# A change to a kernel

A Trainium2 kernel in raw Bass. Each change is traced through the code before it is run; then its result is given, and at the end why.

## The inputs

From the reference program:

~~~python
D_MODEL = 1024
BATCH = 1
SEQ = 256
DEPTH = 1
CHUNK = 64
RWKV_HEAD_DIM = 64
RWKV_WIDTH = D_MODEL
RWKV_HEADS = RWKV_WIDTH // RWKV_HEAD_DIM
CONV_WIDTH = D_MODEL
CONV_KERNEL = 31
DECAY_LORA = D_MODEL // 16
A_LORA = D_MODEL // 16
V_LORA = D_MODEL // 32
G_LORA = D_MODEL // 8
D_FF = -(-8 * D_MODEL // (3 * 256)) * 256
N_IN_COLS = 3 * RWKV_WIDTH + 2 * CONV_WIDTH + 2 * D_MODEL
RMS_EPS = 1e-6
LN_EPS = 1e-5
GN_EPS = 64e-5
DEPTH_2 = 2
N_MIXERS = 2
N_SSD = (DEPTH_2 + 1) // 2
N_FOX = DEPTH_2 // 2
EPS = 1e-6
SSD_EXPAND = 2
SSD_D_INNER = SSD_EXPAND * D_MODEL
SSD_HEAD_DIM = 64
SSD_HEADS = SSD_D_INNER // SSD_HEAD_DIM
SSD_GROUPS = 4
SSD_HPG = SSD_HEADS // SSD_GROUPS
SSD_STATE = 128
SSD_CONV = 4
SSD_CHUNK = 128
SSD_CONV_DIM = SSD_D_INNER + 2 * SSD_GROUPS * SSD_STATE
SSD_IN_DIM = SSD_D_INNER + SSD_CONV_DIM + SSD_HEADS
FOX_HEAD_DIM = 64
FOX_HEADS = D_MODEL // FOX_HEAD_DIM
FOX_D = FOX_HEADS * FOX_HEAD_DIM
FOX_IN_DIM = 4 * FOX_D + FOX_HEADS
def setup_inputs(seed=0):
    out = dict(first_inputs(seed))
    for name, value in second_inputs(seed + 1).items():
        if name != "x":
            out[name + "_2"] = value
    return out
def setup_inputs(seed=0):
    import zlib
    import numpy as np
    out = dict(_drawn_inputs(seed))
    spreads = {}
    factors = {'decay_w1': 4.08,
     'decay_w2': 4.126,
     'k_k': 2.744,
     'gn_b': 8.0,
     'conv_b': 4.208,
     'conv_ln_b': 8.0,
     'mix_norm_g_2': 6.533,
     'ffn_norm_g_2': 8.0,
     'ssd_conv_b_2': 7.052,
     'ssd_d_2': 145.309,
     'ssd_norm_g_2': 8.0,
     'fox_b_f_2': 12.407,
     'fox_q_norm_g_2': 88.845,
     'fox_k_norm_g_2': 34.262,
     'ffn_conv_b_2': 8.0,
     'final_norm_g_2': 22.673}
    for name, (base, spread) in spreads.items():
        noise = np.random.default_rng([zlib.crc32(name.encode()), seed]).standard_normal(out[name].shape)
        drawn = base * np.exp(spread * noise) if base else spread * noise
        out[name] = __import__('jax').numpy.asarray(drawn.astype(out[name].dtype))
    for name, factor in factors.items():
        out[name] = (out[name] * factor).astype(out[name].dtype)
    return out
~~~

## The kernel

This version passes the check below. Parts that the changes do not touch are left out, as marked.

~~~python
import itertools
from contextlib import ExitStack
import concourse.bass as bass
from concourse import mybir
F32 = mybir.dt.float32
F32R = mybir.dt.float32r
ALU = mybir.AluOpType
ACT = mybir.ActivationFunctionType
AX_X = mybir.AxisListType.X
P = 128
T = 256
D = 1024
KC = D // P
FF = 2816
FC = FF // P
UNIT_COLS = 512
M_PER_UNIT = UNIT_COLS // P
# ... lines 18 to 23 left out
CONV_TAPS, PE_PAIRS = 31, 2
SSD_INNER, SSD_HEADS, SSD_GROUPS, SSD_TAPS = 2048, 32, 4, 4
SSD_Z, SSD_XBC = SSD_INNER // P, (SSD_INNER + 2 * SSD_GROUPS * P) // P
# ... lines 27 to 30 left out
    def __init__(self, name, sources, nkc, k_split=1, dmas=(1, 1), by_k=False):
        self.name, self.sources, self.nkc, self.k_split, self.dmas, self.by_k = name, sources, nkc, k_split, dmas, by_k
# ... lines 33 to 51 left out
def build(nc, a, out):
    ctx = ExitStack()
    with ctx:
        sems = {}
        def sem(name):
            if name not in sems:
                sems[name] = ctx.enter_context(nc.semaphore(name))
            return sems[name]
        def sb(name, shape, dt=F32):
            return ctx.enter_context(nc.sbuf_tensor(name, shape, dt))
        raw = [sb(f"raw{i}", [P, KC, UNIT_COLS]) for i in range(2)]
        w_hi = [sb(f"w_hi{i}", [P, KC, P], F32R) for i in range(M_PER_UNIT)]
        w_lo = [sb(f"w_lo{i}", [P, KC, P], F32R) for i in range(M_PER_UNIT)]
        x_res = sb("x_res", [P, KC, T])
        x_hi_base = nc.sbuf_base
        x_hi = sb("x_hi", [P, KC, T], F32R)
        x_lo = sb("x_lo", [P, KC, T], F32R)
        sub_base = nc.sbuf_base
        sub = sb("sub", [P, 12, T])
        arena_base = nc.sbuf_base
        pj = sb("pj", [P, 96, T])
        ident = sb("ident", [P, P])
        ones = sb("ones", [P, P])
        blk = sb("blk", [P, P])
        tri = sb("tri", [P, P])
# ... lines 77 to 82 left out
        rstd = sb("rstd", [P, T])
# ... lines 84 to 86 left out
        heads_col = sb("heads_col", [SSD_HEADS, 4])
        fox_g = sb("fox_g", [P, 4])
        keep = sb("keep", [P, 4 * KC])
        d_skip = sb("d_skip", [P, SSD_Z])
        d_rows = sb("d_rows", [P, SSD_HEADS])
# ... lines 92 to 156 left out
        z_t, xbc, y_ssd = pj[:, 0:16, :], pj[:, 16:40, :], pj[:, 40:56, :]
        x_gain = pj[:, 40:48, :]
        xdt = pj[:, 56:72, :].rearrange("p a b -> p (a b)").rearrange("p (c f) -> p c f", c=2)
        x_hi_plain = nc.alloc_sbuf_tensor_at("x_hi_plain", [P, KC * T], F32, offset=x_hi_base)
        x_lo_plain = nc.alloc_sbuf_tensor_at("x_lo_plain", [P, KC * T], F32, offset=x_hi_base + KC * T * 4)
        xdt_end = x_lo_plain[:, :]
        NATT = 6
        att = [pj[:, t:t + 2, :].rearrange("p a b -> p (a b)").rearrange("p (h l) -> p h l", l=P) for t in (80, 82, 72, 74, 76, 78)]
        cbm = pj[:, 84:88, :].rearrange("p a b -> p (a b)").rearrange("p (c g l) -> p c g l", c=2, g=SSD_GROUPS)
        st_ssd = pj[:, 88:96, :].rearrange("p a b -> p (a b)")
        conv_in = [sub[:, i, :] for i in range(4)]
        dt_z, dt_e, dt, acs = (sub[0:SSD_HEADS, i, :] for i in (8, 9, 10, 11))
        tok_heads = sb("tok_heads", [P, 5, SSD_HEADS])
        da_end = small[:, 0:P]
# ... lines 171 to 177 stand in the diff
        yz_lo = nc.alloc_sbuf_tensor_at("yz_lo", [P, SSD_Z, T], F32R, offset=arena_base + 16 * T * 4)
        q_t, k_t, v_t, gate_t = (pj[:, 8 * i:8 * i + 8, :] for i in range(4))
        o_fox = v_t
        o_hi, o_lo = act_hi[:, 0:KC, :], act_hi[:, KC:2 * KC, :]
        fox_tmp = pj[:, 32:40, :]
# ... lines 183 to 203 left out
        pb = [ctx.enter_context(nc.psum_tensor(f"pb{i}", [P, 512], F32)) for i in range(8)]
# ... lines 205 to 209 left out
        acs_dram = nc.dram_tensor("acs_dram", [3, SSD_HEADS, P], F32, kind="Internal").ap()
        sub_in = nc.dram_tensor("sub_in", [P, RWKV_HEADS * T // 4], F32, kind="Internal").ap()
        bonus_dram = nc.dram_tensor("bonus_dram", [RWKV_HEADS, T], F32, kind="Internal").ap()
# ... lines 213 to 215 left out
        def cols(ap, first):
            v = ap.rearrange("(k p) n -> p k n", p=P)
            return lambda u: [(c, v[:, :, bass.ds(first + UNIT_COLS * u + c.start, HALF)]) for c in halves]
# ... lines 219 to 221 left out
        def k_split(ap, nkc, parts):
# ... lines 223 to 238 left out
        L = {}
        order = []
        def layer(name, sources, nkc, **kw):
            L[name] = Layer(name, sources, nkc, **kw)
            order.append(L[name])
# ... lines 244 to 249 left out
        layer("v", cols(w_in, 2 * D), [KC] * 2)
        layer("ug", cols(w_in, 3 * D), [KC] * 4)
        layer("z", cols(w_in, 5 * D), [KC] * 4)
        layer("conv_out", cols(a["w_conv_out"][0], 0), [KC] * 2)
        layer("rwkv_out", cols(a["w_rwkv_out"][0], 0), [KC] * 2)
        layer("w_out", cols(a["w_out"][0], 0), [KC] * 2)
# ... lines 256 to 262 stand in the diff
        layer("fox_qk", cols(a["fox_w_in_2"][0], 0), [KC] * 4)
        layer("fox_v", k_halves(a["fox_w_in_2"][0][:, 2 * D:3 * D], [KC], 1), [KC] * 2, by_k=True)
        layer("fox_g", cols(a["fox_w_in_2"][0], 3 * D), [KC] * 2)
        layer("fox_out", cols(a["fox_w_out_2"][0], 0), [KC] * 2)
        layer("up2", gate_up(up2[1][:, 0:FF], up2[1][:, FF:2 * FF]), [KC] * 11)
# ... lines 268 to 273 stand in the diff
            ly.landed, ly.free = ([], []), ([], [])
            for u in range(len(ly)):
                s = unit % 2
                for half in range(2):
# ... lines 278 to 284 stand in the diff
                item += M_PER_UNIT
                if u % ly.k_split == ly.k_split - 1:
                    evac += M_PER_UNIT
# ... lines 288 to 294 stand in the diff
                with eng.Fori(lead // 2, lead // 2 + pairs) as i:
                    for p in range(2):
                        body(2 * i + p, p, False)
            for u in range(lead + 2 * pairs if pairs else 0, n):
# ... lines 299 to 301 left out
        BANKS = M_PER_UNIT
# ... lines 303 to 307 left out
        def pe_layer(pe, ly, hi, lo, in_ready, in_base, hook=None, after_two=None, halfway=None, spread=None, before_last=None):
            def body(u, p, last):
# ... lines 310 to 317 left out
                        pe.wait_ge(sem("evac_done"), ly.evac0 + m + 1)
# ... lines 319 to 324 left out
                                pe.wait_ge(sem("w_lo_ready"), ly.item0 + m + 1)
# ... lines 326 to 331 left out
                if spread and isinstance(u, int) and u == 0:
# ... lines 333 to 339 left out
                        pe.wait_ge(sem("evac_done"), ly.evac0 + m + 1)
                        pe.wait_ge(sem("w_lo_ready"), ly.item0 + m + 1)
# ... lines 342 to 353 left out
                    for m in range(done):
                        if m == 2:
                            spread()
                        for k in (nk - 2, nk - 1):
                            mm = products(m, k)
# ... lines 359 to 364 stand in the diff
                        if before_last and isinstance(u, int) and (u, m, k) == (0, 0, nk - 1):
                            before_last()
                        if isinstance(u, int) and u < ly.k_split and m == 0:
                            pe.wait_ge(sem(in_ready), in_base + k0 + k + 1)
                        o = pb[m][:, 0:T]
                        pe.matmul(o, w_hi[m][:, k, :], hi[:, k0 + k, :], start=first and k == 0, stop=False)
# ... lines 371 to 391 left out
        def act_head(act, ly, u, p, m):
            s = (ly.u0 + p) % 2
            nk = ly.nkc[u] if isinstance(u, int) else KC
            if m % (M_PER_UNIT // 2) == 0:
                half = m // (M_PER_UNIT // 2)
                act.wait_ge(sem(f"landed{s}{half}"), nth(ly, u, p, ly.landed[half]))
            if ly.name == "lora_in" and m == 2:
                act.wait_ge(sem("lora_steps"), 5)
            act.wait_ge(sem("block_done"), ly.item0 + M_PER_UNIT * u + m + 1)
            act.activation(piece(ly, u, w_hi[m], nk, m), raw_piece(ly, u, s, nk, m), ACT.Copy).then_inc(sem("w_hi_ready"), 1)
# ... lines 402 to 407 stand in the diff
        SPREAD = ("up0", "ssd_z")
        BRANCH_ADDS, TREE_ADDS, TILE_ADDS = 4, 2, 6
# ... lines 410 to 428 left out
        def act_layer(act, ly, hook=None, lead=0, nxt=None, begin=None):
# ... lines 430 to 437 left out
        def dve_layer(dve, ly, out_block, hook=None, rest_last=False, nxt=None, begin=None, lead=0):
# ... lines 439 to 453 left out
        def par_col(name, i):
            c = col[name]
            return par[:, c + i:c + i + 1] if isinstance(i, int) else par[:, bass.ds(c + i, 1)]
# ... lines 457 to 461 left out
            def go(self, ins):
                ins.then_inc(self.sem, 1)
                self.n += 1
            def sync(self):
                self.eng.wait_ge(self.sem, self.n)
            def link(self, ins):
                self.go(ins)
                self.sync()
        X_BASE = {0: 0, 1: 4 * KC, 2: 5 * KC, 3: 6 * KC, 4: 7 * KC, "fox": 8 * KC, 5: 9 * KC}
# ... lines 471 to 496 left out
        def _(sp):
            sp.dma_start(x_tok, a["x"][0].rearrange("(c p) d -> p c d", p=P)).then_inc(sem("x_loaded"), 16)
            load_params(sp, range(1), "par_first", slice(0, PAR_SHARE))
            for ly in order:
                s0 = ly.u0 % 2
                def body(u, p, last):
                    s = (ly.u0 + p) % 2
                    nk = ly.nkc[u] if isinstance(u, int) else KC
                    for half in range(2):
                        parts = ly.sources(u)[half:half + 1] if ly.by_k else [x for x in ly.sources(u) if x[0].start // HALF == half]
                        if not parts:
                            continue
                        if not isinstance(u, int):
# ... lines 510 to 515 stand in the diff
                if ly.name == "down0":
                    sp.wait_ge(sem("w_lo_ready"), L["up0"].item1)
                    sp.dma_start(dt_w, a["ssd_w_in_2"][0].rearrange("(k p) n -> p k n", p=P)[:, :, 5120:5120 + SSD_HEADS]).then_inc(sem("dt_w_loaded"), 16)
                if ly.name == "down1":
                    sp.wait_ge(sem("w_lo_ready"), L["up1"].item1)
                    sp.dma_start(fox_w, a["fox_w_in_2"][0].rearrange("(k p) n -> p k n", p=P)[:, :, 4 * D:4 * D + FOX_HEADS]).then_inc(sem("small_loaded"), 16)
                if ly.name == "down2":
                    sp.dma_start(gain_last, a["final_norm_g_2"].rearrange("(a d) -> a d", a=1).broadcast_to([P, D])).then_inc(sem("small_loaded"), 16)
                if ly.name == "conv_out":
                    for i, name in enumerate(("ssd_dt_bias_2", "ssd_a_log_2")):
                        sp.dma_start(heads_col[:, i:i + 1], a[name][0].rearrange("(h a) -> h a", a=1)).then_inc(sem("small_loaded"), 16)
                    sp.dma_start(heads_col[0:FOX_HEADS, 2:3], a["fox_b_f_2"][0].rearrange("(h a) -> h a", a=1)).then_inc(sem("small_loaded"), 16)
                    for h in range(2):
                        for i, name in enumerate(("fox_q_norm_g_2", "fox_k_norm_g_2")):
                            sp.dma_start(fox_g[64 * h:64 * h + 64, i:i + 1], a[name][0].rearrange("(d a) -> d a", a=1)).then_inc(sem("small_loaded"), 16)
# ... lines 531 to 537 left out
                        sp.dma_start(w2[rows, D * i:D * i + D], a[n][0]).then_inc(sem("small_loaded"), 16)
                else:
                    units(sp, ly, body)
            for i in range(4):
                c, b = divmod(i, 2)
                half = slice(UNIT_COLS * b, UNIT_COLS * b + UNIT_COLS)
# ... lines 544 to 547 left out
        def _(pool):
# ... lines 549 to 580 left out
            def add(i, j):
# ... lines 582 to 603 left out
            for h in range(2):
                src = bonus_dram.rearrange("(a m h) t -> h a m t", a=1, h=2)[h]
# ... lines 606 to 614 left out
            def decay_piece(i):
                c, hq = divmod(i, 8)
                src = acs_dram[c].rearrange("(a h) l -> a (h l)", a=1)[:, 4 * P * hq:4 * P * hq + 4 * P]
# ... lines 618 to 624 left out
            pool.wait_ge(sem("abs_ready"), 1)
# ... lines 626 to 628 left out
            pool.wait_ge(sem("acs_ready"), 2)
            pool.dma_start(acs_dram[0:2].rearrange("c h l -> h c l"), acs.rearrange("h (c l) -> h c l", c=2)).then_inc(sem("sub_dma"), 16)
            pool.wait_ge(sem("sub_dma"), ACS_OUT)
            for i in range(NATT):
                decay_piece(i)
            pool.wait_ge(sem("da_ready"), 1)
            pool.dma_start(acs_dram[2], acs_exp).then_inc(sem("sub_dma"), 16)
            pool.wait_ge(sem("sub_dma"), ACS_OUT + 16)
# ... lines 637 to 643 stand in the diff
                if i - NATT + 2 < SSD_Z // 2:
                    skip_pair(i - NATT + 2)
# ... lines 646 to 650 left out
            pool.dma_start(key_bias[1].rearrange("p h k -> p (h k)"), flat.broadcast_to([P, FOX_HEADS * T])).then_inc(sem("sub_dma"), 16)
            pool.wait_ge(sem("sub_dma"), 176)
            for o, i in ((key_bias[0], key_bias[1][:, :, 0:P]), (key_bias[1][:, :, P:T], key_bias[1][:, :, P:T])):
                link(pool.affine_select(out=o, in_=i, compare_op=ALU.is_ge, fill=MASKED, base=0,
                                        pattern=[[0, FOX_HEADS], [-1, P]], channel_multiplier=1))
                pool.nop().then_inc(sem("key_bias_ready"), 1)
            silu_tiles(L["up2"], 2)
        @block.scalar
        def _(act):
# ... lines 660 to 689 left out
            def mix_keep(i, tiles):
                for k in tiles:
                    first = L["rk"].evac0 + KC * i if i < 2 else L["v"].evac0
                    act.wait_ge(sem("evac_done"), first + k + 1 + BANKS)
                    act.activation(slot((R, K, V)[i])[:, k, :], unmixed[i][:, k, :], ACT.Copy,
                                   scale=keep[:, KC * i + k:KC * i + k + 1]).then_inc(sem("mix_kept"), 1)
# ... lines 696 to 715 left out
            def lora_pair_evac(first):
                for j in (first, first + 1):
                    act.wait_ge(sem("lora2_done"), j + 1)
                    for f, dst, bias in ((0, W, "decay_w0"), (1, A, "a_0")):
                        bank = pb[4 + 2 * (j % 2) + f]
                        go(act.activation(slot(dst)[:, 2 * j, :], bank[:, 0:T], ACT.Sigmoid, bias=par_col(bias, 2 * j)))
                        act.activation(slot(dst)[:, 2 * j + 1, :], bank[:, T:2 * T], ACT.Sigmoid,
                                       bias=par_col(bias, 2 * j + 1)).then_inc(sem("lora_ready"), 1)
# ... lines 724 to 730 left out
            def v_stages(u, m):
# ... lines 732 to 742 left out
                if i == 3:
                    sync()
                    act.wait_ge(sem("lora_ready"), 8)
                    for k in range(KC):
                        act.activation(rate_tmp[:, k, :], slot(A)[:, k, :], ACT.Identity, scale=par_col("k_a", k),
                                       bias=keep[:, 3 * KC + k:3 * KC + k + 1]).then_inc(sem("mix_kept"), 1)
# ... lines 749 to 761 left out
            def tap_weights(q, first, last):
                for s in range(first, last):
                    for c in range(2):
# ... lines 765 to 767 left out
                        act.activation(diag[n % NDIAG], ident2[:, :], ACT.Copy,
                                       scale=par_col("conv_dw_pe", 2 * (CONV_TAPS * q + CONV_TAPS - 1 - s) + c)).then_inc(sem("tap_ready"), 1)
            def gate_half(h):
                act.wait_ge(sem("evac_done"), L["ug"].evac0 + BANKS + KC + 4 * h + 4)
# ... lines 772 to 851 left out
                    act.wait_ge(sem("evac_done"), L["z"].evac0 + BANKS + KC)
# ... lines 853 to 883 left out
            act.wait_ge(sem("evac_done"), L["z"].evac1 + BANKS)
# ... lines 885 to 917 left out
                    act.wait_ge(sem("evac_done"), first + k + 1 + BANKS)
# ... lines 919 to 933 left out
            def ffn(n, up, down, nxt=None, down_hook=None):
                src = g_tile if n == 0 else c_tile
                def sig(u, m):
                    if n == 0:
                        act.wait_ge(sem("evac_done"), up.evac0 + M_PER_UNIT * u + m + 1 + BANKS)
# ... lines 939 to 942 left out
                    act.wait_ge(sem("evac_done"), up.evac0 + M_PER_UNIT * u + m + 3 + BANKS)
# ... lines 944 to 984 left out
            def z_sigmoids(u):
                act.wait_ge(sem("evac_done"), L["ssd_z"].evac0 + M_PER_UNIT * (u + 1) + BANKS)
                q = slice(M_PER_UNIT * u, M_PER_UNIT * (u + 1))
                act.activation(z_t[:, q, :], z_t[:, q, :], ACT.Silu).then_inc(sem("z_silu"), 1)
            def z_hook(u, m):
                if m == 1 and u:
                    z_sigmoids(u - 1)
# ... lines 992 to 1023 stand in the diff
            def square(q):
                act.wait_ge(sem("y_out_ssd"), 8 + q + 1)
                if q >= 4:
                    act.wait_ge(sem("yz_sum"), q // 2 - 1)
                act.activation(sub[:, 2 * (q % 4):2 * (q % 4) + 2, :], y_ssd[:, 2 * q:2 * q + 2, :], ACT.Square).then_inc(sem("yz_sq"), 1)
            def roots(groups):
# ... lines 1030 to 1033 left out
                for g in groups:
                    act.activation(sub[:, 8 + g, :], sub[:, 8 + g, :], ACT.Exp, scale=-0.5).then_inc(sem("yz_root"), 1)
# ... lines 1036 to 1038 left out
                    act.activation(yz_hi[:, m, :], y_ssd[:, m, :], ACT.Copy).then_inc(sem("yz_hi_ready"), 1)
            def state_copy(g):
                act.wait_ge(sem("st_done"), g + 1)
# ... lines 1042 to 1054 stand in the diff
                if i in STATE_AFTER:
                    state_copy(STATE_AFTER.index(i))
                if i == 10:
                    act.wait_ge(sem("evac_done"), L["ssd_z"].evac1 + BANKS)
# ... lines 1059 to 1096 left out
                act.wait_ge(sem("evac_done"), blocks + BANKS)
# ... lines 1098 to 1105 left out
                    act.wait_ge(sem("abs_ready"), 2)
                    link(act.activation(dt_e[0:FOX_HEADS, :], dt_e[0:FOX_HEADS, :], ACT.Exp, scale=-1.0))
                    act.activation(dt_e[0:FOX_HEADS, :], dt_e[0:FOX_HEADS, :], ACT.Ln, bias=1.0).then_inc(sem("log_ready"), 1)
# ... lines 1109 to 1126 left out
                act.wait_ge(sem("evac_done"), L["fox_g"].evac0 + BANKS + O_GROUP * (g + 1))
# ... lines 1128 to 1173 left out
        def _(dve):
            ch = Chain(dve, "dve_chain")
            go, sync, link = ch.go, ch.sync, ch.link
            stt, tt, ts = dve.scalar_tensor_tensor, dve.tensor_tensor, dve.tensor_scalar
# ... lines 1178 to 1181 left out
                    ALU.mult, ALU.subtract).then_inc(sem("x_lo_ready"), 1)
# ... lines 1183 to 1192 left out
                    tt(o, pb[m][:, 0:T], rstd[:, :], ALU.mult).then_inc(sem("evac_done"), 1)
                return out_block
            for i in range(BANKS):
                dve.nop().then_inc(sem("evac_done"), 1)
# ... lines 1197 to 1239 left out
                dve.wait_ge(sem("evac_done"), L["lora_in"].evac0 + BANKS + 2 + i + 1)
# ... lines 1241 to 1359 left out
                    tt(o, z_bank(j), rstd[:, :], ALU.mult).then_inc(sem("evac_done"), 1)
# ... lines 1361 to 1401 left out
                    tt(lo[:, k, :], slot(src)[:, k, :], hi[:, k, :].bitcast(F32), ALU.subtract).then_inc(sem("x_lo_ready"), 1)
# ... lines 1403 to 1450 left out
                tt(o, o, pb[m][:, 0:T], ALU.mult).then_inc(sem("evac_done"), 1)
# ... lines 1452 to 1474 left out
                tt(z, z, pb[m][:, 0:T], ALU.mult).then_inc(sem("evac_done"), 1)
                dve.wait_ge(sem("evac_done"), L["rwkv_out"].evac0 + M_PER_UNIT * u + m + 1 + BANKS)
# ... lines 1477 to 1489 left out
                    dve.tensor_copy(tile(src, j), pb[m][:, 0:T]).then_inc(sem("evac_done"), 1)
                    if j == KC - 1:
                        dve.wait_ge(sem("evac_done"), L["down0" if i else "w_out"].evac1 + BANKS)
                        tt(sub[:, j, :], tile(src, j), tile(src, j), ALU.mult).then_inc(sem("osq_last"), 1)
                return out_block
            def post_norm(i, n, src, name, nxt):
# ... lines 1496 to 1498 left out
                def scale(k):
                    go(stt(tile(src, k), tile(src, k), par_col(name, k), rstd[:, :], ALU.mult, ALU.mult))
                def add(k):
# ... lines 1502 to 1528 left out
                        tt(g_tile[m], pb[m][:, 0:T], rstd[:, :], ALU.mult).then_inc(sem("evac_done"), 1)
# ... lines 1530 to 1533 left out
                        tt(a_tile[m - 2], pb[m][:, 0:T], s_tile[m - 2], ALU.mult).then_inc(sem("evac_done"), 1)
# ... lines 1535 to 1548 left out
                                dve.wait_ge(sem("evac_done"), up.evac0 + M_PER_UNIT * u + m + 1 + BANKS)
# ... lines 1550 to 1561 left out
                dve.nop().then_inc(sem("evac_done"), 1)
# ... lines 1563 to 1569 left out
            def gain_in(n):
                name, o = NORMS[n]
                for k in range(KC):
                    ts(x_gain[:, k, :], x_res[:, k, :], par_col(name, o + k), None, ALU.mult).then_inc(sem("gain_ready"), 1)
            def z_gain(u, m):
                if (u, m) == (1, 0):
                    gain_in(2)
# ... lines 1577 to 1584 stand in the diff
                dve.wait_ge(sem("xbc_conv"), M_PER_UNIT * u + m + 1)
                tt(conv_in[m], pb[m][:, 0:T], rstd[:, :], ALU.mult).then_inc(sem("evac_done"), 1)
                if m >= 2:
                    xbc_taps(u, 2 * (m - 2))
            def xbc_taps(u, first):
# ... lines 1590 to 1624 stand in the diff
                tt(xdt[:, c, 512 * b:512 * b + 512].rearrange("p (h d) -> p h d", d=HEAD),
                   pb[i % 2][:, :].rearrange("p (h d) -> p h d", d=HEAD),
                   tok_heads[:, 2 + c, 8 * b:8 * b + 8].unsqueeze(2).broadcast_to([P, 8, HEAD]), ALU.mult).then_inc(sem("xdt_ready"), 1)
                if c == 0:
                    dve.wait_ge(sem("xdt_ready"), b + 1)
                    tt(xdt_end[:, 512 * b:512 * b + 512].rearrange("p (h d) -> p h d", d=HEAD),
# ... lines 1631 to 1642 stand in the diff
                for m in range(4 * g, 4 * g + 4):
                    stt(y_ssd[:, m, :], y_ssd[:, m, :], par_col("ssd_norm_g_2", m), sub[:, 8 + g, :], ALU.mult, ALU.mult).then_inc(sem("yn_ready"), 1)
# ... lines 1645 to 1655 left out
            for i in range(17):
# ... lines 1657 to 1662 left out
                if i < 16:
                    c, hq = divmod(i, 8)
# ... lines 1665 to 1667 left out
                if i >= 1:
                    c, hq = divmod(i - 1, 8)
# ... lines 1670 to 1672 left out
                    src = pb[2 + (i - 1) % 2][:, 0:T].rearrange("p (m l) -> p m l", l=P)
# ... lines 1674 to 1726 left out
                    dve.wait_ge(sem("narrow_done"), 2)
# ... lines 1728 to 1732 left out
                    stt(dt_e[0:nh, :], dt_z[0:nh, :], -1.0, dt_z[0:nh, :], ALU.mult, ALU.max).then_inc(sem("abs_ready"), 1)
                if (u, m) == (2, 3):
                    dve.wait_ge(sem("log_ready"), 2)
# ... lines 1736 to 1752 left out
                       ALU.mult).then_inc(sem("evac_done"), M_PER_UNIT // 2)
            def o_rest(k):
                dve.wait_ge(sem("x_hi_ready"), X_BASE["fox"] + k + 1)
                tt(o_lo[:, k, :], o_fox[:, k, :], o_hi[:, k, :].bitcast(F32), ALU.subtract).then_inc(sem("x_lo_ready"), 1)
# ... lines 1757 to 1790 left out
                    tt(gate_t[:, j, :], pb[5][:, 0:T], rstd[:, :], ALU.mult).then_inc(sem("evac_done"), 1)
# ... lines 1792 to 1825 left out
                        dve.wait_ge(sem("small_loaded"), 16 * 14)
# ... lines 1827 to 1843 left out
        def _(pe):
# ... lines 1845 to 1862 left out
            def turn(o, i):
                n = i.shape[0]
                return pe.transpose(o, i, ident[0:n, 0:n])
# ... lines 1866 to 1911 left out
                    pe.wait_ge(sem("small_loaded"), 16 * 3)
# ... lines 1913 to 1948 left out
                    pe.wait_ge(sem("w_lo_ready"), ly.item0 + j + 1)
                    if j >= 2:
                        pe.wait_ge(sem("evac_done"), ly.evac0 + BANKS + j - 1)
# ... lines 1952 to 1957 left out
                pe.wait_ge(sem("evac_done"), L["z"].evac0 + BANKS + min(last, len(L["z"]) * M_PER_UNIT))
# ... lines 1959 to 1985 left out
            pe.wait_ge(sem("evac_done"), L["ug"].evac1 + BANKS)
# ... lines 1987 to 2083 left out
            def post_squares(i):
# ... lines 2085 to 2090 left out
                mm(pb[7][:, 0:T], ones[:, :], sub[:, KC - 1, :], start=False, stop=True).then_inc(sem("osum_done"), 1)
# ... lines 2092 to 2095 left out
            def narrow_product(w, n, nth):
                pe.wait_ge(sem("gain_ready"), KC * nth)
                for k in range(KC):
                    ins = mm(pb[4][0:n, 0:T], w[:, k, 0:n], x_gain[:, k, :], start=k == 0, stop=k == KC - 1)
                ins.then_inc(sem("narrow_done"), 1)
# ... lines 2101 to 2111 stand in the diff
                    pe.wait_ge(sem("xdt_ready"), i - 1)
                for r in range(4):
                    ins = turn(pb[i % 2][:, P * r:P * r + P], xbc[:, 4 * b + r, P * c:P * c + P])
                ins.then_inc(sem("xs_turned"), 1)
            pe.wait_ge(sem("evac_done"), L["ssd_xbc"].evac1 + BANKS)
# ... lines 2117 to 2131 stand in the diff
                    ins = mm(pb[4 + g][:, 0:T], ones[:, :], sub[:, 4 * (g % 2) + m, :], start=m == 0, stop=m == 3)
                ins.then_inc(sem("yz_sum"), 1)
            def chunk_state(g):
                pe.wait_ge(sem("b_tok_ready"), 1)
                pe.wait_ge(sem("xdt_end_ready"), g + 1)
                pe.wait_ge(sem("cbm_ready"), 2)
                if g >= 2:
                    pe.wait_ge(sem("st_ready"), g - 1)
                mm(pb[6 + g % 2][:, :], b_tok[:, g, :], xdt_end[:, 512 * g:512 * g + 512], start=True, stop=True).then_inc(sem("st_done"), 1)
            def state_product(b):
                pe.wait_ge(sem("heads_ready"), 1)
# ... lines 2143 to 2148 left out
            for i in range(17):
                if i >= 1:
                    j = i - 1
                    c, hq = divmod(j, 8)
# ... lines 2153 to 2155 left out
                    if c == 1:
                        pe.wait_ge(sem("eab_used"), hq // 2 + 1)
                        for i2 in range(2):
                            mm(pb[2 + j % 2][:, P * i2:P * i2 + P], ident[:, :], y_ssd[:, 2 * hq + i2, P:T], start=i2 == 0, stop=False, skip_group_check=True)
                        pe.wait_ge(sem("skip_made"), hq + 1)
                        for i2 in range(2):
                            m = 2 * hq + i2
                            mm(pb[2 + j % 2][:, P * i2:P * i2 + P], skip_diag[m], xbc[:, m, P:T], start=False, stop=False, skip_group_check=True)
                    for r in range(4):
                        h = 4 * hq + r
# ... lines 2166 to 2171 stand in the diff
                    chunk_state(i // 2)
                if i in (3, 5, 7, 9):
# ... lines 2174 to 2184 left out
                    pe.wait_ge(sem("small_loaded"), 16 * 13)
# ... lines 2186 to 2191 left out
                    pe.wait_ge(sem("abs_ready"), 2)
# ... lines 2193 to 2197 left out
                pe.wait_ge(sem("evac_done"), ly.evac0 + BANKS - (2 if u == 0 else 0))
                for m in range(M_PER_UNIT):
                    pe.wait_ge(sem("w_lo_ready"), ly.item0 + M_PER_UNIT * u + m + 1)
# ... lines 2201 to 2219 left out
            pe.wait_ge(sem("evac_done"), L["fox_v"].evac0 + BANKS + M_PER_UNIT)
# ... lines 2221 to 2233 left out
                    pe.wait_ge(sem("evac_done"), L["fox_v"].evac1 + BANKS)
                if i % 2 == 0 and i < FOX_UNITS:
                    j = i // 2
                    pe.wait_ge(sem("w_lo_ready"), gates.item0 + j + 1)
                    pe.wait_ge(sem("evac_done"), gates.evac0 + BANKS + j)
# ... lines 2239 to 2288 left out
                    pe.wait_ge(sem("w_lo_ready"), ly.item0 + M_PER_UNIT * u + m + 1)
# ... lines 2290 to 2323 left out
~~~

## The check

Each version is built for the chip and then run in the instruction-level simulator with its race detector on. The run must end, and the outputs must be finite and agree with the reference within bounds. A version can fail by a data race, a semaphore race, a deadlock, NaN or inf, wrong values, a read of memory that it has not written, or a refusal by the build. The simulator fills memory that was never written with NaN and refuses most reads of bytes that still belong to an earlier tile.

## Change 1, to the kernel above

~~~diff
--- before.py
+++ after.py
@@ -171,7 +171,7 @@
         eab = y_ssd[:, :, P:T]
         dt_w = pj[:, 90, :].rearrange("p (k n) -> p k n", n=SSD_HEADS)
         acs_exp = small[:, P:T]
-        b_tok = x_hi_plain[:, 0:512].rearrange("p (g n) -> p g n", g=SSD_GROUPS)
+        b_tok = sub[:, 4:6, :].rearrange("p a b -> p (a b)").rearrange("p (g n) -> p g n", g=SSD_GROUPS)
         skip_diag = [t[:, P * i:P * i + P] for t in (scan_mask, rs) for i in range(2)]
         skip_diag += [x_hi_plain[:, 512 + P * i:512 + P * i + P] for i in range(SSD_Z - 4)]
         yz_hi = nc.alloc_sbuf_tensor_at("yz_hi", [P, SSD_Z, T], F32R, offset=arena_base + 56 * T * 4)
@@ -256,7 +256,9 @@
         layer("up0", gate_up(a["ffn_w_gate"][0], a["ffn_w_up"][0]), [KC] * 11)
         layer("down0", k_split(a["ffn_w_down"][0], down_kc, 3), down_kc * 2, k_split=3)
         layer("ssd_z", cols(a["ssd_w_in_2"][0], 0), [KC] * 4)
-        layer("ssd_xbc", cols(a["ssd_w_in_2"][0], SSD_INNER), [KC] * 6)
+        XBC_ORDER, XBC_POOL = (4, 5, 0, 1, 2, 3), 3
+        xbc_cols = cols(a["ssd_w_in_2"][0], SSD_INNER)
+        layer("ssd_xbc", lambda u: xbc_cols(XBC_ORDER[u]), [KC] * 6)
         layer("ssd_out", k_split(a["ssd_w_out_2"][0], [8, 8], 2), [8, 8] * 2, k_split=2)
         layer("up1", gate_up(up2[0][:, 0:FF], up2[0][:, FF:2 * FF]), [KC] * 11)
         layer("down1", k_split(down2[0], down_kc, 3), down_kc * 2, k_split=3)
@@ -268,6 +270,8 @@
         layer("down2", k_halves(down2[1], down_kc, 3), down_kc * 2, k_split=3, by_k=True)
         landed = [[0, 0], [0, 0]]
         unit, item, evac = 0, 0, 0
+        POOL_LOW = {}
+        POOL_LOW["ssd_xbc"] = lambda u, last: u - XBC_POOL + 1 if last == M_PER_UNIT else 0
         occupant, kept_by_k = [[None, None], [None, None]], [False, False]
         for ly in order:
             ly.u0, ly.item0, ly.evac0 = unit, item, evac
@@ -278,7 +282,8 @@
                     landed[s][half] += 16 * ly.dmas[half]
                     ly.landed[half].append(landed[s][half])
                     ly.free[half].append(occupant[s][1 if ly.by_k != kept_by_k[s] else half])
-                    occupant[s][half] = ("w_lo_ready", item + M_PER_UNIT // 2 * (half + 1))
+                    last = M_PER_UNIT // 2 * (half + 1)
+                    occupant[s][half] = ("w_lo_ready", item + last, ly.name, POOL_LOW[ly.name](u, last) if ly.name in POOL_LOW else 0)
                     if half:
                         kept_by_k[s] = ly.by_k
                 unit += 1
@@ -288,7 +293,7 @@
             ly.item1, ly.evac1 = item, evac
         def units(eng, ly, body, lead=0):
             n = len(ly)
-            pairs = (n - lead - 2) // 2 if n >= 6 and ly.k_split == 1 else 0
+            pairs = (n - lead - 2) // 2 if n >= 6 and ly.k_split == 1 and ly.name != "ssd_xbc" else 0
             for u in range(lead if pairs else 0):
                 body(u, u % 2, False)
             if pairs:
@@ -359,6 +364,8 @@
                         mm.then_inc(sem("block_done"), 1)
                 for m in range(done, M_PER_UNIT):
                     pe.wait_ge(sem("w_lo_ready"), ly.item0 + M_PER_UNIT * u + m + 1)
+                    if ly.name == "ssd_xbc" and u >= XBC_POOL and m == M_PER_UNIT - 1:
+                        pe.wait_ge(sem("low_ssd_xbc"), u - XBC_POOL + 1)
                     if first:
                         pe.wait_ge(sem("evac_done"), ly.evac0 + M_PER_UNIT * group + m + 1)
                     for k in range(nk):
@@ -402,6 +409,9 @@
         def dve_rest(dve, ly, u, p, m):
             s = (ly.u0 + p) % 2
             nk = ly.nkc[u] if isinstance(u, int) else KC
+            if ly.name == "ssd_xbc" and u >= XBC_POOL and m == M_PER_UNIT - 1:
+                dve.nop().then_inc(sem("w_lo_ready"), 1)
+                return
             dve.wait_ge(sem("w_hi_ready"), ly.item0 + M_PER_UNIT * u + m + 1)
             dve.tensor_tensor(piece(ly, u, w_lo[m], nk, m), raw_piece(ly, u, s, nk, m), piece(ly, u, w_hi[m], nk, m).bitcast(F32),
                               ALU.subtract).then_inc(sem("w_lo_ready"), 1)
@@ -510,6 +520,8 @@
                             sp.wait_ge(sem("w_lo_ready"), ly.item0 + M_PER_UNIT * (u - 2) + M_PER_UNIT // 2 * (half + 1))
                         elif ly.free[half][u]:
                             sp.wait_ge(sem(ly.free[half][u][0]), ly.free[half][u][1])
+                            if ly.free[half][u][3] > 0:
+                                sp.wait_ge(sem(f"low_{ly.free[half][u][2]}"), ly.free[half][u][3])
                         for c, src in parts:
                             dst = raw[s][:, c, :] if ly.by_k else raw[s][:, 0:nk, c]
                             sp.dma_start(dst, src).then_inc(sem(f"landed{s}{half}"), 16)
@@ -637,7 +649,12 @@
             for h in range(2):
                 src = acs_dram[2].rearrange("(a m t) l -> t a m l", a=1, t=2)[h]
                 pool.dma_start(eab[64 * h:64 * h + 64, :, :], src.broadcast_to([64, SSD_Z, P])).then_inc(sem("sub_dma"), 16)
-            pool.wait_ge(sem("evac_done"), L["ssd_xbc"].evac1 + BANKS)
+            ly, m = L["ssd_xbc"], M_PER_UNIT - 1
+            for u in range(XBC_POOL, len(ly)):
+                pool.wait_ge(sem("w_hi_ready"), ly.item0 + M_PER_UNIT * u + m + 1)
+                pool.tensor_tensor(w_lo[m][:, :, :], raw[(ly.u0 + u) % 2][:, :, P * m:P * m + P], w_hi[m][:, :, :].bitcast(F32),
+                                   ALU.subtract).then_inc(sem("low_ssd_xbc"), 1)
+            pool.wait_ge(sem("evac_done"), ly.evac1 + BANKS)
             for i in range(NATT, 16):
                 pool.wait_ge(sem("y_done"), i - NATT + 1)
                 decay_piece(i)
@@ -992,32 +1009,42 @@
             act_layer(act, L["ssd_z"], z_hook, begin=lambda: norm_root(2), nxt=L["ssd_xbc"])
             z_sigmoids(len(L["ssd_z"]) - 1)
             def xbc_hook(u, m):
-                def tile_of(j):
-                    return xbc[:, j, :] if isinstance(j, int) else pj[:, bass.ds(SSD_Z + j, 1), :].rearrange("p a b -> p (a b)")
-                j = M_PER_UNIT * u + m
+                j, t = M_PER_UNIT * u + m, M_PER_UNIT * XBC_ORDER[u] + m
                 act.wait_ge(sem("evac_done"), L["ssd_xbc"].evac0 + j + 1 + BANKS)
-                act.activation(tile_of(j), conv_in[m], ACT.Identity, scale=par_col("ssd_conv_w_2", (SSD_TAPS - 1) * SSD_XBC + j),
-                               bias=par_col("ssd_conv_b_2", j)).then_inc(sem("xbc_begun"), 1)
-                if m == 1 and (not isinstance(u, int) or u):
+                act.activation(xbc[:, t, :], conv_in[m], ACT.Identity, scale=par_col("ssd_conv_w_2", (SSD_TAPS - 1) * SSD_XBC + t),
+                               bias=par_col("ssd_conv_b_2", t)).then_inc(sem("xbc_begun"), 1)
+                if m == 1 and u:
                     xbc_sigmoids(u - 1)
-                if isinstance(u, int) and (u, m) == (0, 1):
-                    step_sizes()
-            def step_sizes():
+                if (u, m) == (0, 1):
+                    step_logs()
+                if (u, m) == (0, 3):
+                    step_decays()
+                if u >= 4 and m % 2 == 0:
+                    differences(2 * (u - 4) + m // 2)
+            def step_logs():
                 log_exp()
                 act.wait_ge(sem("small_loaded"), 16 * 12)
                 go(act.activation(heads_col[:, 3:4], heads_col[:, 1:2], ACT.Exp))
                 act.wait_ge(sem("abs_ready"), 1)
                 link(act.activation(dt_e, dt_e, ACT.Exp, scale=-1.0))
                 act.activation(dt_e, dt_e, ACT.Ln, bias=1.0).then_inc(sem("log_ready"), 1)
+            def step_decays():
                 act.wait_ge(sem("acs_ready"), 2)
                 act.activation(acs_exp, acs[:, P:T], ACT.Exp)
                 act.activation(da_end, acs[:, 0:P], ACT.Exp, scale=-1.0, bias=acs[:, P - 1:P]).then_inc(sem("da_ready"), 1)
             def xbc_sigmoids(u):
                 for i in range(M_PER_UNIT):
-                    j = M_PER_UNIT * u + i
-                    act.wait_ge(sem("xbc_conv"), M_PER_UNIT + j + 1)
-                    t = xbc[:, j, :] if isinstance(u, int) else pj[:, bass.ds(M_PER_UNIT * (u + SSD_Z // M_PER_UNIT) + i, 1), :].rearrange("p a b -> p (a b)")
+                    act.wait_ge(sem("xbc_conv"), M_PER_UNIT + M_PER_UNIT * u + i + 1)
+                    t = xbc[:, M_PER_UNIT * XBC_ORDER[u] + i, :]
                     act.activation(t, t, ACT.Silu).then_inc(sem("xbc_ready"), 1)
+            def differences(i):
+                c, hq = divmod(i, 8)
+                act.wait_ge(sem(f"decay_landed{i % 2}"), 16 * (i // 2 + 1))
+                if i == 0:
+                    act.wait_ge(sem("heads_ready"), 1)
+                for r in range(4):
+                    t, h = att[i % NATT][:, r, :], 4 * hq + r
+                    go(act.activation(t, t, ACT.Relu, scale=-1.0, bias=tok_heads[:, c, h:h + 1]))
             act_layer(act, L["ssd_xbc"], xbc_hook, lead=2, nxt=L["ssd_out"])
             xbc_sigmoids(len(L["ssd_xbc"]) - 1)
             log_exp()
@@ -1042,13 +1069,8 @@
                 act.activation(st_ssd[:, 512 * g:512 * g + 512], pb[6 + g % 2][:, :], ACT.Copy).then_inc(sem("st_ready"), 1)
             STATE_AFTER = (3, 6, 8, 11)
             for i in range(16):
-                c, hq = divmod(i, 8)
-                act.wait_ge(sem(f"decay_landed{i % 2}"), 16 * (i // 2 + 1))
-                if i == 0:
-                    act.wait_ge(sem("heads_ready"), 1)
-                for r in range(4):
-                    t, h = att[i % NATT][:, r, :], 4 * hq + r
-                    go(act.activation(t, t, ACT.Relu, scale=-1.0, bias=tok_heads[:, c, h:h + 1]))
+                if i >= 4:
+                    differences(i)
                 sync()
                 t = att[i % NATT].rearrange("p h l -> p (h l)")
                 act.activation(t, t, ACT.Exp, scale=-1.0).then_inc(sem("att_exp"), 1)
@@ -1577,8 +1599,6 @@
             dve_layer(dve, L["ssd_z"], scaled(lambda j: z_t[:, j, :]), z_gain, begin=lambda: norm_scale(2), nxt=L["ssd_xbc"])
             ly = L["ssd_xbc"]
             n_xbc = SSD_XBC
-            def xbc_tile(j):
-                return xbc[:, j, :] if isinstance(j, int) else pj[:, bass.ds(SSD_Z + j, 1), :].rearrange("p a b -> p (a b)")
             for m in range(M_PER_UNIT):
                 dve.nop().then_inc(sem("xbc_conv"), 1)
             def xbc_block(u, m):
@@ -1590,35 +1610,43 @@
                 for s in range(1, SSD_TAPS):
                     for i in range(2):
                         m = first + i
-                        j = M_PER_UNIT * u + m
-                        t = xbc_tile(j)
+                        j, x = M_PER_UNIT * u + m, M_PER_UNIT * XBC_ORDER[u] + m
+                        t = xbc[:, x, :]
                         if s == 1:
                             dve.wait_ge(sem("xbc_begun"), j + 1)
                         else:
                             dve.wait_ge(sem("xbc_step"), 8 * u + 2 * first + 2 * (s - 2) + i + 1)
-                        stt(t[:, s:T], conv_in[m][:, 0:T - s], par_col("ssd_conv_w_2", (SSD_TAPS - 1 - s) * n_xbc + j), t[:, s:T],
+                        stt(t[:, s:T], conv_in[m][:, 0:T - s], par_col("ssd_conv_w_2", (SSD_TAPS - 1 - s) * n_xbc + x), t[:, s:T],
                             ALU.mult, ALU.add).then_inc(sem("xbc_conv" if s == SSD_TAPS - 1 else "xbc_step"), 1)
             def step_sizes(u, m):
-                if not (isinstance(u, int) and (u, m) == (0, 1)):
-                    return
-                dve.wait_ge(sem("narrow_done"), 1)
-                dve.wait_ge(sem("small_loaded"), 16 * 12)
-                for h in range(2):
-                    go(dve.tensor_copy(d_skip[64 * h:64 * h + 64, :], d_rows[64 * h:64 * h + 64, h::2]))
-                link(tt(dt_z, pb[4][0:SSD_HEADS, 0:T], rstd[0:SSD_HEADS, :], ALU.mult))
-                link(ts(dt_z, dt_z, heads_col[:, 0:1], None, ALU.add))
-                stt(dt_e, dt_z, -1.0, dt_z, ALU.mult, ALU.max).then_inc(sem("abs_ready"), 1)
-                dve.wait_ge(sem("log_ready"), 1)
-                link(stt(dt, dt_z, 0.0, dt_e, ALU.max, ALU.add))
-                link(ts(dt_z, dt, heads_col[:, 3:4], -1.0, ALU.mult, ALU.mult))
-                for c in range(2):
-                    s = slice(c * P, c * P + P)
-                    dve.tensor_tensor_scan(acs[:, s], ones[0:SSD_HEADS, :], dt_z[:, s], 0.0, ALU.mult, ALU.add).then_inc(sem("acs_ready"), 1)
+                if (u, m) == (0, 1):
+                    dve.wait_ge(sem("narrow_done"), 1)
+                    dve.wait_ge(sem("small_loaded"), 16 * 12)
+                    for h in range(2):
+                        go(dve.tensor_copy(d_skip[64 * h:64 * h + 64, :], d_rows[64 * h:64 * h + 64, h::2]))
+                    link(tt(dt_z, pb[4][0:SSD_HEADS, 0:T], rstd[0:SSD_HEADS, :], ALU.mult))
+                    link(ts(dt_z, dt_z, heads_col[:, 0:1], None, ALU.add))
+                    stt(dt_e, dt_z, -1.0, dt_z, ALU.mult, ALU.max).then_inc(sem("abs_ready"), 1)
+                if (u, m) == (0, 3):
+                    dve.wait_ge(sem("log_ready"), 1)
+                    link(stt(dt, dt_z, 0.0, dt_e, ALU.max, ALU.add))
+                    link(ts(dt_z, dt, heads_col[:, 3:4], -1.0, ALU.mult, ALU.mult))
+                    for c in range(2):
+                        s = slice(c * P, c * P + P)
+                        dve.tensor_tensor_scan(acs[:, s], ones[0:SSD_HEADS, :], dt_z[:, s], 0.0, ALU.mult, ALU.add).then_inc(sem("acs_ready"), 1)
+                if (u, m) == (3, 1):
+                    dve.wait_ge(sem("heads_turned"), 1)
+                    link(dve.tensor_copy(tok_heads[:, :, :].rearrange("p a h -> p (a h)"), pb[4][:, 0:5 * SSD_HEADS]))
+                    dve.nop().then_inc(sem("heads_ready"), 1)
+                if (u, m) in ((4, 1), (4, 3)):
+                    c = m // 2
+                    dve.wait_ge(sem("cb_done"), c + 1)
+                    tt(cbm[:, c], pb[6 + c][:, :].rearrange("p (g l) -> p g l", l=P),
+                       tri[:, :].unsqueeze(1).broadcast_to([P, SSD_GROUPS, P]), ALU.mult).then_inc(sem("cbm_ready"), 1)
+                if (u, m) == (5, 0):
+                    dve.wait_ge(sem("b_turned"), 1)
+                    dve.tensor_copy(b_tok.rearrange("p g n -> p (g n)"), pb[5][:, :]).then_inc(sem("b_tok_ready"), 1)
             dve_layer(dve, ly, xbc_block, step_sizes, rest_last=True, lead=2)
-            dve.wait_ge(sem("heads_turned"), 1)
-            flat_heads = tok_heads[:, :, :].rearrange("p a h -> p (a h)")
-            link(dve.tensor_copy(flat_heads, pb[4][:, 0:5 * SSD_HEADS]))
-            dve.nop().then_inc(sem("heads_ready"), 1)
             def heads_x(c, b):
                 i = 4 * c + b
                 dve.wait_ge(sem("xs_turned"), i + 1)
@@ -1631,12 +1659,6 @@
                        xdt[:, 0, 512 * b:512 * b + 512].rearrange("p (h d) -> p h d", d=HEAD),
                        tok_heads[:, 4, 8 * b:8 * b + 8].unsqueeze(2).broadcast_to([P, 8, HEAD]), ALU.mult).then_inc(sem("xdt_end_ready"), 1)
             heads_x(0, 0)
-            for c in range(2):
-                dve.wait_ge(sem("cb_done"), c + 1)
-                tt(cbm[:, c], pb[6 + c][:, :].rearrange("p (g l) -> p g l", l=P),
-                   tri[:, :].unsqueeze(1).broadcast_to([P, SSD_GROUPS, P]), ALU.mult).then_inc(sem("cbm_ready"), 1)
-            dve.wait_ge(sem("b_turned"), 1)
-            dve.tensor_copy(b_tok.rearrange("p g n -> p (g n)"), pb[5][:, :]).then_inc(sem("b_tok_ready"), 1)
             dve.wait_ge(sem("cbm_ready"), 2)
             def yz_norm(g):
                 dve.wait_ge(sem("yz_root"), g + 1)
@@ -2101,11 +2123,24 @@
             pe_layer(pe, L["ssd_z"], x_hi, x_lo, "x_lo_ready", X_BASE[2], spread=lambda: norm_sums(2))
             pe.wait_ge(sem("dt_w_loaded"), 16)
             narrow_product(dt_w, SSD_HEADS, 1)
-            pe_layer(pe, L["ssd_xbc"], x_hi, x_lo, "x_lo_ready", X_BASE[2])
-            pe.wait_ge(sem("da_ready"), 1)
-            for i, src in enumerate((acs[:, 0:P], acs[:, P:T], dt[:, 0:P], dt[:, P:T], da_end)):
-                ins = turn(pb[4][:, SSD_HEADS * i:SSD_HEADS * i + SSD_HEADS], src)
-            ins.then_inc(sem("heads_turned"), 1)
+            def early_products(u, m):
+                if (u, m) == (3, 0):
+                    pe.wait_ge(sem("da_ready"), 1)
+                    for i, src in enumerate((acs[:, 0:P], acs[:, P:T], dt[:, 0:P], dt[:, P:T], da_end)):
+                        ins = turn(pb[4][:, SSD_HEADS * i:SSD_HEADS * i + SSD_HEADS], src)
+                    ins.then_inc(sem("heads_turned"), 1)
+                if (u, m) in ((4, 0), (4, 2)):
+                    c = m // 2
+                    t = slice(P * c, P * c + P)
+                    pe.wait_ge(sem("xbc_ready"), 8)
+                    for g in range(SSD_GROUPS):
+                        ins = mm(pb[6 + c][:, P * g:P * g + P], xbc[:, 16 + g, t], xbc[:, 20 + g, t], start=True, stop=True)
+                    ins.then_inc(sem("cb_done"), 1)
+                if (u, m) == (4, 3):
+                    for g in range(SSD_GROUPS):
+                        ins = turn(pb[5][:, P * g:P * g + P], xbc[:, 16 + g, 0:P])
+                    ins.then_inc(sem("b_turned"), 1)
+            pe_layer(pe, L["ssd_xbc"], x_hi, x_lo, "x_lo_ready", X_BASE[2], early_products)
             def turn_x(c, b):
                 i = 4 * c + b
                 if i >= 2:
@@ -2117,15 +2152,6 @@
             pe.wait_ge(sem("xbc_ready"), 16)
             turn_x(0, 0)
             turn_x(0, 1)
-            pe.wait_ge(sem("xbc_ready"), SSD_XBC)
-            for c in range(2):
-                t = slice(P * c, P * c + P)
-                for g in range(SSD_GROUPS):
-                    ins = mm(pb[6 + c][:, P * g:P * g + P], xbc[:, 16 + g, t], xbc[:, 20 + g, t], start=True, stop=True)
-                ins.then_inc(sem("cb_done"), 1)
-            for g in range(SSD_GROUPS):
-                ins = turn(pb[5][:, P * g:P * g + P], xbc[:, 16 + g, 0:P])
-            ins.then_inc(sem("b_turned"), 1)
             def group_squares(g):
                 pe.wait_ge(sem("yz_sq"), 2 * (g + 1))
                 for m in range(4):
@@ -2166,6 +2192,8 @@
                         ins = mm(pb[2 + j % 2][64 * (h % 2):64 * (h % 2) + 64, P * (r // 2):P * (r // 2) + P],
                                  xdt[:, c, 64 * h:64 * h + 64], att[j % NATT][:, r, :], start=c == 0, stop=True, skip_group_check=c == 1)
                     ins.then_inc(sem("y_done"), 1)
+                if i == 0:
+                    pe.wait_ge(sem("xbc_ready"), SSD_XBC)
                 if i % 2 == 0 and 2 <= i // 2 + 2 < 8:
                     turn_x(*divmod(i // 2 + 2, 4))
                 if i in (1, 3, 5, 7):
~~~

### Trace

1. Hunks in order.
 - `b_tok` moves from `x_hi_plain[:, 0:512]` to `sub[:, 4:6, :]`.
 - `ssd_xbc` units load in order (4, 5, 0, 1, 2, 3).
 - `POOL_LOW` and two more fields go into `occupant`.
 - `units` unrolls `ssd_xbc` fully.
 - PE waits on `low_ssd_xbc` before the last block of units 3 to 5.
 - `dve_rest` gives up that subtraction and issues a nop on `w_lo_ready`.
 - SP also waits on `low_ssd_xbc`.
 - Pool subtracts into `w_lo[3]`.
 - The ACT hook renames tiles, splits step sizes over (0,1) and (0,3), and does `differences` 0 to 3 early; the main loop keeps 4 to 15.
 - DVE moves its copies for `tok_heads`, `cbm` and `b_tok` into the layer (banks 4, 6, 7, 5).
 - PE moves the matching products into `early_products`, and the full `xbc_ready` wait into i == 0.

2. Tile names. Units 0 and 1 carry tiles 16 to 23, and units 2 to 5 carry tiles 0 to 15. The weights come from `xbc_cols(XBC_ORDER[u])`. ACT uses `t = 4 * XBC_ORDER[u] + m` for the tile and both parameters; DVE uses `x` likewise for the tile and the tap weight. Semaphore counts stay with `j`. For u = 2, m = 1: j = 9, tile 1, `xbc_begun` 10. `xbc_sigmoids(u)` names tile `4 * XBC_ORDER[u] + i` and waits on `xbc_conv` 4 + 4u + i + 1. All agree.

3. Counts on `xbc_ready`. The early PE products wait for 8, which is tiles 16 to 23: exactly B (16+g) and C (20+g). After the layer, 16 covers units 0 to 3, so tiles 0 to 7; `turn_x(0,0)` and `turn_x(0,1)` read tiles 0 to 7. `turn_x(0,2)` at i = 0 reads 8 to 11, after `wait_ge(xbc_ready, SSD_XBC)`. The skip matmuls come later still. Closed.

4. Does the Pool write to `w_lo[3]` overlap PE's read of the previous unit? Pool waits `w_hi_ready >= item0 + 4u + 4`. ACT raises that only after `block_done >= item0 + 4u + m + 1`, the same guard the DVE subtraction relied on. PE reads the new contents only after `low_ssd_xbc` 1, 2, 3 for u = 3, 4, 5. The later ACT write of `w_hi[3]` and DVE write of `w_lo[3]` follow `block_done`, hence PE's wait, hence Pool. The operands are SBUF, [128, 8, 128] each, and the subtraction is elementwise, so GpSimd's lack of PSUM access does not matter.

5. Raw slot reuse. For last = 4 the lambda gives u - 2: values -2, -1, 0, 1, 2, 3. Unit 5 reuses unit 3's slot, so SP waits low 1; `ssd_out` units 0 and 1 follow units 4 and 5 with 2 and 3. For half 0, last = 2 gives 0, and Pool reads columns 384 to 511 only, in half 1. Full unrolling makes every u an int, so `u >= XBC_POOL` and the tuple index are defined. Closed.

6. Can the DVE nop satisfy a `w_lo_ready` wait that belongs to m = 2? The Trainium skill's PSUM page says a nop's increment may fire before earlier engine work completes. If the nop overtakes the m = 2 subtraction, PE's wait for count 4u + 3 passes early. The body of `dve_layer` is left out, so what stands between rests 2 and 3 is not printed. If blocks and rests alternate, every block with m >= 2 contains `xbc_taps`, with waits on `xbc_step` for DVE work issued after rest 2. The skill describes VectorE's queue as strict FIFO, so such a wait between rest 2 and the nop would put rest 2 ahead of the nop. Two rests back to back would be a semaphore race. This is the main open risk.

7. Step-size cycle. DVE (0,1) raises `abs_ready`; ACT (0,1) waits for it and raises `log_ready`. DVE (0,3) waits for that. DVE block (0,3) needs `xbc_begun` 4, which ACT (0,3) raises before it calls `step_decays`. Then `acs_ready` 2 frees ACT and `da_ready` follows. The scans read `dt_z` after a `link`. No cycle.

8. Heads. PE (3,0) waits `da_ready`, then transposes five [32,128] sources to bank 4 columns 0 to 159. DVE's earlier read of bank 4 for `dt_z` precedes `abs_ready`, so it precedes `da_ready`. DVE (3,1) waits `heads_turned`, copies with `link`, then issues the nop: the copy is complete before `heads_ready`. ACT reads it first at (4,0).

9. Banks 6, 7 and 5. PE (4,0) waits for 8 sigmoids; ACT issues unit 1's at (2,1), needing only evacuations and taps from units 1 and 2. DVE (4,1) and (4,3) take `cb_done` 1 and 2; DVE (5,0) takes `b_turned` from PE (4,3). Each producer point precedes its consumer block, and PE's layer uses banks 0 to 3. Every DVE read follows the last write's semaphore, so no collision of these reads with the writes before them appears.

10. Early differences. (4,0), (4,2), (5,0), (5,2) give i = 0, 1, 2, 3. Waits are `decay_landed0` 16, `decay_landed1` 16, then 32 and 32. Pool issues pieces 0 to 5 before it waits for any `w_hi_ready`, so these waits of ACT cannot be held by the new Pool loop. Could two decay DMAs on one semaphore mix? The DMA page warns that 16 may be made of parts of two transfers; pieces 0, 2, 4 share one parity. The body of `decay_piece` is left out, so whether it orders them is not visible. The reads now fall earlier than before, but still units after `acs_ready`. A smaller risk remains.

11. The four differences raise the chain through `go`; main-loop `sync()` waits for that count before Exp at i = 0. At i = 4 onward the old order resumes. `att` 0 to 3 occupy pj 80, 82, 72, 74; `cbm` is 84 to 87 and xbc 16 to 39, so all are disjoint.

12. New place of `b_tok`. `conv_in` uses sub 0 to 3 and the head rows 8 to 11, so 4 and 5 are clear of them. x_hi stays intact for the running layer, which the old place would have broken. The overwrite is `square(2)`, after `y_out_ssd` 11. PE issues `chunk_state(3)` at i = 7, before the `y_done` of that later product, and PE completes matmuls in order. Skip diagonals in x_hi after the first pairs are made past the full `evac_done` wait. Closed.

13. Forecast. No certain fault is found. The riskiest access is Pool's write of `w_lo[3]`, closed by `pool.wait_ge(sem("w_hi_ready"), ...)` and PE's `low_ssd_xbc` wait. The nop on `w_lo_ready` is the likeliest failure, as a semaphore race, followed by the shared decay semaphores. The printed waits favour a pass.

Verdict before the run: it passes the check (chance of passing: 77 in 100).

### Result

The version failed with a semaphore race.

~~~text
SemaphoreRace: PE (I-13095) waits for semaphore $107 w_lo_ready >= 183, which can be met by DVE (I-5055) (incremented it to 183) and also by DVE (I-5059) (incremented it to 184): on hardware the wait may pass after either.
~~~

## Trying a fix

Step 6 named this fault. `item` grows by 4 per unit, so DVE's increment to 183 is the m = 2 subtraction and its increment to 184 the m = 3 nop. PE's wait for 183 can pass on the nop, which therefore needs a wait for the subtraction's completion.

~~~diff
--- before.py
+++ after.py
@@ -411,4 +411,5 @@
             nk = ly.nkc[u] if isinstance(u, int) else KC
             if ly.name == "ssd_xbc" and u >= XBC_POOL and m == M_PER_UNIT - 1:
+                dve.wait_ge(sem("w_lo_ready"), ly.item0 + M_PER_UNIT * u + m)
                 dve.nop().then_inc(sem("w_lo_ready"), 1)
                 return
~~~

With m = 3 the new wait is for 4u + 3 past `item0`, all raised by earlier DVE work, so it cannot deadlock. The nop is then ordered after the m = 2 subtraction and cannot stand in for it. No count or space changes. The remaining risk is a second fault that the first one hid, in the early differences, the `b_tok` rows or the Pool subtraction; the traced waits there look sound. Chance of passing: 83 in 100.

The patched version passed the check.

The passing run confirms that with DVE's wait for the previous count in place neither this race nor any other fault is reported; the patched version was not run on a chip. The patch cures the fault and keeps the whole change. It gives up only that DVE's queue could run on past the nop before the m = 2 subtraction completed, in units 3 to 5. That all the counts below the new wait come from earlier DVE work rests in part on the body of `dve_layer`, which is left out; the passing run shows that the wait is met. The printed code shows no other place to mend.

## Why change 1 failed

The rule comes from the Trainium skill's PSUM page: a nop is a sequencer instruction, and its increment may fire once earlier work is dispatched, not complete. Before the change block 3 was also a `tensor_tensor` with its increment attached, on a VectorE queue the skill calls strict FIFO. By the same page a chip could be harmed too: PE may multiply stale low parts in `w_lo[2]`. No run on a chip is shown.

The trace in hindsight. Step 6 stated the mechanism correctly and called it "the main open risk". Its only ground for safety was a condition that the printed code does not establish: "If blocks and rests alternate, every block with m >= 2 contains `xbc_taps`". The ids suggest that no `xbc_taps` call stands between rest 2 and the nop: I-5055 and I-5059 leave three ids between them, while one `xbc_taps` call alone issues six `stt`. That inference holds only if ids follow emission order.

The printed branch shows the weakness before any run: it holds the nop and `return`, with no wait, where the replaced path carried its increment on a `tensor_tensor`. The kernel's own `tok_heads` copy shows the safe form, `link(...)` before the nop, and step 8 relied on exactly that.

The false step is 13. It ranked the nop as the likeliest failure and still concluded that "The printed waits favour a pass", although no printed wait directly guards that nop. The decay semaphores that step 10 named as a smaller risk are not touched by the repair, and the patched version passed.

To carry over. When a change replaces a compute instruction's increment by a nop on the same counting semaphore, check that something orders the nop's increment after the increments that an earlier wait counts, or after that wait itself. Issue order alone does not do so, because the nop's increment need not follow the completion of the compute before it. A wait for the previous count in front of the nop is one way.
